# Buffer placement for the last down-projection group of the FFN: the raw weight tile of its second item and the activation operands kept for the deferred products

A Trainium2 kernel in Tile, reviewed for correctness before it was run.

## The reference

~~~python
import jax, jax.numpy as jnp
from jax import lax
import numpy as np
D_MODEL = 1024
BATCH = 1
SEQ = 512
DEPTH = 1
CHUNK = 64
HEAD_DIM = 64
H_SB = 8
H_CH = 8
W_SB = H_SB * HEAD_DIM
W_CH = H_CH * HEAD_DIM
MIX_WIDTH = W_SB + W_CH
LOOKBACK = 8
BAND = (LOOKBACK + 1) * CHUNK
REL_CLIP = 128
Q_BLOCK = 128
D_FF = 2816
PLE_DIM = 256
EPS = 1e-6
NEG_INF = -1e30
kernel_name = "hybrid_stickbreak_chunkattn_macaron_block"
def rms_norm(x, g):
    xf = x.astype(jnp.float32)
    y = xf * lax.rsqrt(jnp.mean(xf * xf, axis=-1, keepdims=True) + EPS)
    return (y * g.astype(jnp.float32)).astype(x.dtype)
def swiglu(x, w_gate, w_up, w_down):
    return (jax.nn.silu(x @ w_gate) * (x @ w_up)) @ w_down
def split_heads(t, n_heads):
    b, s, _ = t.shape
    return t.reshape(b, s, n_heads, HEAD_DIM).transpose(0, 2, 1, 3)
def merge_heads(t):
    b, h, s, d = t.shape
    return t.transpose(0, 2, 1, 3).reshape(b, s, h * d)
def stick_breaking_attention(q, k, v):
    b, h, s, d = q.shape
    nq = s // Q_BLOCK
    scale = d ** -0.5
    q_blocks = q.reshape(b, h, nq, Q_BLOCK, d).transpose(2, 0, 1, 3, 4)
    starts = jnp.arange(nq, dtype=jnp.int32) * Q_BLOCK
    key_pos = jnp.arange(s, dtype=jnp.int32)
    def one_block(args):
        q_blk, start = args
        z = jnp.einsum('bhqd,bhkd->bhqk', q_blk, k,
                       preferred_element_type=jnp.float32) * scale
        q_pos = start + jnp.arange(Q_BLOCK, dtype=jnp.int32)
        before = key_pos[None, :] < q_pos[:, None]
        log_fail = jnp.where(before, jax.nn.log_sigmoid(-z), 0.0)
        later = lax.cumsum(log_fail, axis=3, reverse=True) - log_fail
        log_a = jax.nn.log_sigmoid(z) + later
        a = jnp.where(before, jnp.exp(jnp.where(before, log_a, 0.0)), 0.0)
        return jnp.einsum('bhqk,bhkd->bhqd', a.astype(v.dtype), v)
    out = lax.map(one_block, (q_blocks, starts))
    return out.transpose(1, 2, 0, 3, 4).reshape(b, h, s, d)
def rel_bias_index():
    i = np.arange(CHUNK)[:, None]
    j = np.arange(BAND)[None, :]
    dist = i + LOOKBACK * CHUNK - j
    return jnp.asarray(np.clip(dist, -REL_CLIP, REL_CLIP) + REL_CLIP, dtype=jnp.int32)
def chunk_band_attention(q, k, v, rel_bias):
    b, h, s, d = q.shape
    nc = s // CHUNK
    scale = d ** -0.5
    qc = q.reshape(b, h, nc, CHUNK, d)
    def band(t):
        tc = t.reshape(b, h, nc, CHUNK, d)
        tp = jnp.pad(tc, ((0, 0), (0, 0), (LOOKBACK, 0), (0, 0), (0, 0)))
        return jnp.concatenate([tp[:, :, w:w + nc] for w in range(LOOKBACK + 1)], axis=3)
    kb, vb = band(k), band(v)
    bias = rel_bias.astype(jnp.float32)[:, rel_bias_index()]
    z = jnp.einsum('bhnqd,bhnkd->bhnqk', qc, kb,
                   preferred_element_type=jnp.float32) * scale + bias[None, :, None]
    slot_chunk = jnp.arange(BAND, dtype=jnp.int32) // CHUNK
    chunk_id = jnp.arange(nc, dtype=jnp.int32)
    valid = (chunk_id[:, None] + slot_chunk[None, :] - LOOKBACK) >= 0
    z = jnp.where(valid[None, None, :, None, :], z, NEG_INF)
    prob = jax.nn.softmax(z, axis=-1)
    o = jnp.einsum('bhnqk,bhnkd->bhnqd', prob.astype(vb.dtype), vb)
    return o.reshape(b, h, s, d)
def setup_inputs(seed: int = 0) -> dict:
    key = jax.random.key(seed)
    ks = jax.random.split(key, 24)
    f32 = jnp.float32
    def w(k, shape, fan_in):
        return jax.random.normal(k, shape, f32) * (fan_in ** -0.5)
    def gain(k, n):
        return 1.0 + 0.05 * jax.random.normal(k, (DEPTH, n), f32)
    return {
        "x": jax.random.normal(ks[0], (BATCH, SEQ, D_MODEL), f32),
        "p": jax.random.normal(ks[1], (DEPTH, BATCH, SEQ, PLE_DIM), f32),
        "g_ffn1_pre": gain(ks[2], D_MODEL),
        "g_ffn1_post": gain(ks[3], D_MODEL),
        "w_ffn1_gate": w(ks[4], (DEPTH, D_MODEL, D_FF), D_MODEL),
        "w_ffn1_up": w(ks[5], (DEPTH, D_MODEL, D_FF), D_MODEL),
        "w_ffn1_down": w(ks[6], (DEPTH, D_FF, D_MODEL), D_FF),
        "g_mix_pre": gain(ks[7], D_MODEL),
        "g_mix_post": gain(ks[8], D_MODEL),
        "w_in": w(ks[9], (DEPTH, D_MODEL, 3 * MIX_WIDTH), D_MODEL),
        "g_out_sb": gain(ks[10], W_SB),
        "g_out_ch": gain(ks[11], W_CH),
        "rel_bias": 0.02 * jax.random.normal(ks[12], (DEPTH, H_CH, 2 * REL_CLIP + 1), f32),
        "w_out": w(ks[13], (DEPTH, MIX_WIDTH, D_MODEL), MIX_WIDTH),
        "g_ffn2_pre": gain(ks[14], D_MODEL),
        "g_ffn2_post": gain(ks[15], D_MODEL),
        "w_ffn2_gate": w(ks[16], (DEPTH, D_MODEL, D_FF), D_MODEL),
        "w_ffn2_up": w(ks[17], (DEPTH, D_MODEL, D_FF), D_MODEL),
        "w_ffn2_down": w(ks[18], (DEPTH, D_FF, D_MODEL), D_FF),
        "w_ple_proj": w(ks[19], (DEPTH, PLE_DIM, D_MODEL), PLE_DIM),
        "w_ple_gate": w(ks[20], (DEPTH, D_MODEL, D_MODEL), D_MODEL),
        "g_ple_post": gain(ks[21], D_MODEL),
    }
def reference(x, p, g_ffn1_pre, g_ffn1_post, w_ffn1_gate, w_ffn1_up, w_ffn1_down,
              g_mix_pre, g_mix_post, w_in, g_out_sb, g_out_ch, rel_bias, w_out,
              g_ffn2_pre, g_ffn2_post, w_ffn2_gate, w_ffn2_up, w_ffn2_down,
              w_ple_proj, w_ple_gate, g_ple_post):
    h = x
    for i in range(DEPTH):
        f = swiglu(rms_norm(h, g_ffn1_pre[i]), w_ffn1_gate[i], w_ffn1_up[i], w_ffn1_down[i])
        h = h + 0.5 * rms_norm(f, g_ffn1_post[i])
        u = rms_norm(h, g_mix_pre[i])
        qkv = u @ w_in[i]
        q_a, k_a, v_a, q_b, k_b, v_b = jnp.split(
            qkv, np.cumsum([W_SB, W_SB, W_SB, W_CH, W_CH])[:5].tolist(), axis=-1)
        o_a = stick_breaking_attention(split_heads(q_a, H_SB), split_heads(k_a, H_SB),
                                       split_heads(v_a, H_SB))
        o_b = chunk_band_attention(split_heads(q_b, H_CH), split_heads(k_b, H_CH),
                                   split_heads(v_b, H_CH), rel_bias[i])
        mixed = jnp.concatenate([rms_norm(merge_heads(o_a), g_out_sb[i]),
                                 rms_norm(merge_heads(o_b), g_out_ch[i])], axis=-1)
        h = h + rms_norm(mixed @ w_out[i], g_mix_post[i])
        f = swiglu(rms_norm(h, g_ffn2_pre[i]), w_ffn2_gate[i], w_ffn2_up[i], w_ffn2_down[i])
        h = h + 0.5 * rms_norm(f, g_ffn2_post[i])
        e = (p[i] @ w_ple_proj[i]) * jax.nn.sigmoid(h @ w_ple_gate[i])
        h = h + rms_norm(e, g_ple_post[i])
    return h
_drawn_inputs = setup_inputs
def setup_inputs(seed=0):
    import zlib
    import numpy as np
    out = dict(_drawn_inputs(seed))
    spreads = {}
    factors = {'rel_bias': 8.0, 'g_ffn2_pre': 2.837, 'g_ffn2_post': 4.064, 'g_ple_post': 2.999}
    for name, (base, spread) in spreads.items():
        noise = np.random.default_rng([zlib.crc32(name.encode()), seed]).standard_normal(out[name].shape)
        drawn = base * np.exp(spread * noise) if base else spread * noise
        out[name] = __import__('jax').numpy.asarray(drawn.astype(out[name].dtype))
    for name, factor in factors.items():
        out[name] = (out[name] * factor).astype(out[name].dtype)
    return out
~~~

## The kernel before

This version deadlocked:

~~~text
DeadlockException: Deadlock detected!
Tile wy117_3674 (needed by I-3675, InstDMACopy from kernel.py::142) is waiting for a slot of tag 'wy' of pool 'wp' (bufs=1); all of that tag's slots are held by wy110_3505.
Tile wr124_3805 (needed by I-3806, InstDMACopy from kernel.py::151) is waiting for a slot of tag 'wx' of pool 'wp' (bufs=3); all of that tag's slots are held by wr123_3803, wx104_3324, wx111_3536.
Tile wr131_4396 (needed by I-4397, InstDMACopy from kernel.py::151) is waiting for a slot of tag 'wr' of pool 'wp' (bufs=2); all of that tag's slots are held by wr126_3850, wr127_3869.
If the tiles on a line above must be live at the same time, raise bufs= for their tag or give some of them another tag.
  line 1051, in kernel: with tile.TileContext(nc, schedule_with_timeline_sim=True) as tc:
~~~

Parts that the change does not touch are left out, as marked.

~~~python
from contextlib import ExitStack, contextmanager
import numpy as np
import concourse.bass as bass
import concourse.tile as tile
from concourse import mybir
from concourse._compat import with_exitstack
F32 = mybir.dt.float32
F32R = mybir.dt.float32r
I32 = mybir.dt.int32
AF = mybir.ActivationFunctionType
ALU = mybir.AluOpType
PSUM = bass.MemoryType.PSUM
P = 128
T = 512
HT = 256
D = 1024
KD = 8
DFF = 2816
KF = 22
EPS = 1e-6
LOOK = 3
RAW = 2
LAG_T = 3
LAG_AV = 5
START = 15
FILL = (2, 4, 3, 4, 3, 3, 2, 2, 4, 3, 2, 2, 3, 3, 2, 3, 4, 3, 2, 0, 4, 3, 2, 2, 2, 3, 4, 3, 4, 3, 3, 2, 3, 2, 1, 3, 3, 4, 4, 3, 2, 4, 2, 3, 3, 2, 4, 2, 3, 3, 1, 1, 1, 4, 3, 1, 3, 0, 0, 1, 0, 1, 1, 0, 1, 0, 0, 0, 0)
G_F1PRE, G_F1POST, G_MPRE, G_MPOST, G_F2PRE, G_F2POST, G_SB, G_CH = 0, 8, 16, 24, 32, 40, 48, 52
HALVES = ((0, HT), (HT, T))
PLAIN = 4
PAIRS = (KF - PLAIN) // 2
GROUPS = ((0, PLAIN), (4, 10), (10, 16), (16, 20), (20, KF))
BUILD = 3
GAPS = (("U0", 0), ("U2", 0), ("U4", 0), ("U3", 0), ("U6", 0), ("U5", 0), ("s0", 2), ("s2", 0), ("U1", 0))
ORDER = (0, 1, 2, 4, 3, 6, 5)
# ... lines 35 to 37 left out
DUP = True
ACT_SCALE = (0, 1)
B_AT, B_FIRST, NEXT_AT = 5, 0, (5, 7, 7, 7)
WARM = 9
TAIL_ROOT = 3
PLAN = (("v", 0, 0), ("v", 0, 1), ("qk", 2), ("qk", 3), ("v", 1, 0), ("qk", 4), ("qk", 5), ("qk", 6), ("v", 1, 1), ("qk", 7))
@with_exitstack
def block_kernel(ctx, tc, xT, pT, gains, ident_d, bias_d, wgu1, wst1, wd1, wdst1, wqk, wv, wo, wgu2, wst2, wd2, wdst2, wpp, wpg, gple, out):
    nc = tc.nc
    pe, act, dve, pool = nc.tensor, nc.scalar, nc.vector, nc.gpsimd
    cp = ctx.enter_context(tc.tile_pool(name="const", bufs=1))
    wp = ctx.enter_context(tc.tile_pool(name="wp", bufs=4))
    up = ctx.enter_context(tc.tile_pool(name="up", bufs=1))
    up.tile([P, 48], F32, name="place", tag="place", bufs=1)
    tp = ctx.enter_context(tc.tile_pool(name="tp", bufs=4))
    pp = ctx.enter_context(tc.tile_pool(name="pp", bufs=2, space=PSUM))
    ctx.enter_context(tc.manual_schedule(engines={mybir.EngineType.PE}))
    h = cp.tile([P, KD, T], F32, name="h")
    ident = cp.tile([P, P], F32, name="ident")
    ones = cp.tile([P, P], F32, name="ones")
    gt = cp.tile([P, 64], F32, name="gt")
    acc = cp.tile([P, T], F32, name="acc")
    Rpre = cp.tile([P, T], F32, name="Rpre")
    eps = cp.tile([P, 1], F32, name="eps")
    Rc, rq = cp.tile([P, 4], F32, name="Rc"), cp.tile([P, 8], F32, name="rq")
    Rq, nRq = rq[:, 0:4], rq[:, 4:8]
    def psum(tag, name, cols=T):
        return pp.tile([P, cols], F32, name=name, tag=tag, bufs=2)
    def tmp(name, tag):
        return tp.tile([P, T], F32, name=name, tag=f"t{tag}", bufs=1)
    def small(name):
        return tp.tile([P, 4], F32, name=name, tag=name.rstrip("01"), bufs=1)
    def gcol(base, k):
        return gt[:, base + k:base + k + 1]
    chunks = []
    def ffn_order():
        items = []
        for p in range(PAIRS):
            items.append((p,))
            for g in range(1, len(GROUPS) - 1):
                if p == (GROUPS[g][1] - PLAIN) // 2:
                    items += [(g, q) for q in range(2)]
        places = {7 * n + 2 * i: ("p", op, item) for n, item in enumerate(items) for i, op in enumerate(ORDER)}
        plain = [("d", 0, m) for m in range(KD)]
        for place, d in zip((-2, -1, 1, 3, 5), plain[3:]):
            places[place] = d
        end = 7 * len(items) + 6
        x, y = items[-2:]
        late_ops = [places.pop(7 * (len(items) - n) + 2 * i) for n in (2, 1) for i in (5, 6)]
        for n, m in enumerate((0, 1, 4, 5, 2, 3, 6, 7)):
            places[7 * len(items) - 5 + 2 * (n // 2) + n % 2 / 2 + 0.25] = ("t", 0, m)
        steps = [("e", 0, m) for m in range(3)] + [places[i] for i in sorted(places)]
        (x6, x5, y6, y5), t = late_ops, [("t", 1, m) for m in range(KD)]
        return steps, [x6, x5, *t[4:6], y6, *t[0:2], y5, *t[6:8], *t[2:4]]
    ffn_steps, ffn_rest = ffn_order()
    def ffn_chunks(w_gu, w_st, w_d, w_dst, first=0):
        chunks.extend((w_gu[c], 1024) for c in range(first, 4 + 2 * PLAIN - 4))
        for kind, a, b in ffn_steps + ffn_rest:
            if kind == "t":
                if (a, b) == (0, 0):
                    chunks.extend((w_d[KD + c], 1024) for c in range(2))
            elif kind != "p":
                chunks.append((w_d[b], PLAIN * P))
            elif len(b) == 1:
                chunks.append((w_st[b[0]], (a, b, 1024)))
            else:
                chunks.append((w_dst[b[0] - 1, b[1]], (a, b, (GROUPS[b[0]][1] - GROUPS[b[0]][0]) * P)))
    ffn_chunks(wgu1, wst1, wd1, wdst1)
    mixer_at = len(chunks)
    qk_chunks = [(wqk[g, i, j], 1024) for g in range(2) for i in range(4) for j in range(2)]
    v_chunks = [(wv[g, i, c], 1024) for g in range(2) for i in range(2) for c in range(2)]
    chunks.extend(qk_chunks[:4])
    for kind, *at in PLAN:
        if kind == "qk":
            chunks.extend(qk_chunks[2 * at[0]:2 * at[0] + 2])
        else:
            chunks.extend(v_chunks[4 * at[0] + 2 * at[1]:4 * at[0] + 2 * at[1] + 2])
    out_chunks = [(wo[g, c], 1024) for g in range(2) for c in range(4)]
    lead_chunks = [(wgu2[c], 1024) for c in range(4)]
    chunks.extend(out_chunks[:4 + B_FIRST] + lead_chunks + out_chunks[4 + B_FIRST:])
    lead_at = len(chunks) - 8 + B_FIRST
    ffn_chunks(wgu2, wst2, wd2, wdst2, 4)
    deep = set(range(mixer_at, lead_at + 8 - B_FIRST))
    ple_at = len(chunks)
    chunks.append((pT, 1024))
    chunks.extend((wpp[c], 1024) for c in range(2))
    chunks.extend((wpg[c], 1024) for c in range(8))
    deep.update(range(ple_at, len(chunks)))
    raws, splits, marks = {}, {}, {}
    tp.tile([P, 8], F32, name="pad", tag="pad", bufs=1)
    pos, n_dma, n_split = [0], [0], [0]
    SUMS = {0: ("x", (0, 0), (1, 0)), 1: ("r", (0, 1), None), 2: ("x", None, (1, 1)), 3: ("x", None, (0, 1)),
            4: ("y", (1, 1), (1, 0)), 5: ("x", None, None), 6: ("y", None, None)}
    running = {}
    def emit_dma(cuts=1, queues=(nc.sync,)):
        i = n_dma[0]
        src, n = chunks[i]
        n_dma[0] += 1
        if isinstance(n, tuple):
            op, item, n = n
            kind, block, _ = SUMS[op]
            if block is None:
                return
            r = wp.tile([P, 1024], F32, name=f"w{kind}{i}", tag=f"w{kind}", bufs={"x": 3, "y": 1, "r": RAW}[kind])
            nc.sync.dma_start(out=r[:, :n], in_=src[block[0], block[1]][:, :n])
            if kind == "r":
                raws[i] = r
            else:
                running[kind, item] = r
            return
        tag = "wx" if i in deep and (i - (ple_at if i >= ple_at else mixer_at)) % 5 < 3 else "wr"
        r = wp.tile([P, 1024], F32, name=f"wr{i}", tag=tag, bufs={"wx": 3, "wr": RAW}[tag])
        for q in range(cuts):
            queues[q % len(queues)].dma_start(out=r[:, q * n // cuts:(q + 1) * n // cuts], in_=src[:, q * n // cuts:(q + 1) * n // cuts])
        raws[i] = r
    apart = {lead_at + j: None for j in range(4)}
    def emit_split(cuts=1, between=None):
        i = n_split[0]
        src, n = chunks[i]
        n_split[0] += 1
        add = None
        if isinstance(n, tuple):
            op, item, n = n
            kind, _, add = SUMS[op]
            r = raws.pop(i) if kind == "r" else running[kind, item]
        else:
            r = raws.pop(i)
        if i in apart:
            splits[i] = apart[i]()
            for q, (hi, lo) in enumerate(zip(*splits[i])):
                split_to(hi[:], lo[:], r[:, q * T:(q + 1) * T])
            return
        if i in late:
            hi, lo = late[i]()
        else:
            hi, lo = (wp.tile([P, 1024], F32R, name=f"w{q}{i}", tag=f"w{q}", bufs=4) for q in "hl")
        for q in range(cuts):
            a, b = q * n // cuts, (q + 1) * n // cuts
            with behind("evac"):
                marks["split"] = split_to(hi[:, a:b], lo[:, a:b], r[:, a:b])
            if between is not None and q == 0:
                between()
        splits[i] = (hi, lo)
        if add is not None:
            sum_in(r[:, :n], src[add[0], add[1]][:, :n])
    def sum_in(r, block):
        pool.dma_start(out=r, in_=block, accum_op=ALU.add)
    late = {}
    def ensure(i):
        i = min(i, len(chunks) - 1)
        while n_split[0] <= i:
            while n_dma[0] < min(n_split[0] + (5 if n_dma[0] in deep else RAW), len(chunks)):
                emit_dma()
            emit_split()
    def get(look=LOOK):
        while pos[0] in apart:
            pos[0] += 1
        i = pos[0]
        pos[0] += 1
        ensure(i + look)
        return splits.pop(i)
    pending = []
    def at(n, fn):
        pending.append([n, fn])
    def mm3(ps, hi, lo, mh, ml, start, stop, skip=False):
        pe.matmul(ps, hi, mh, start=start, stop=False, skip_group_check=skip)
        pe.matmul(ps, hi, ml, start=False, stop=False, skip_group_check=skip)
        pe.matmul(ps, lo, mh, start=False, stop=stop, skip_group_check=skip)
        for item in list(pending):
            item[0] -= 1
            if item[0] == 0:
                pending.remove(item)
                item[1]()
    def chain(name, a, c0, c1, n, R, root=False):
        b0, b1 = c0 // P, c1 // P
        ps = psum("T", f"{name}_ss", 4)
        for b in range(b0, b1):
            pe.matmul(ps[:, b:b + 1], a[:, b * P:(b + 1) * P], ones[:, 0:1], start=True, stop=True)
        rsqrt(ps, b0, b1, n, R, root)
    def rsqrt(ps, b0, b1, n, R, root=False):
        x, xh, y, t1, s = (small(q) for q in ("nx", "nxh", "ny", "nt", "ns"))
        w = slice(b0, b1)
        if root:
            marks["root"] = act.activation(x[:, w], ps[:, w], AF.Sqrt, bias=eps[:], scale=1.0 / n).ins,
            dve.tensor_scalar(xh[:, w], ps[:, w], -0.5 / n, -0.5 * EPS, ALU.mult, ALU.add)
            dve.reciprocal(y[:, w], x[:, w])
        else:
            dve.tensor_scalar(x[:, w], ps[:, w], 1.0 / n, EPS, ALU.mult, ALU.add)
            dve.tensor_scalar(xh[:, w], ps[:, w], -0.5 / n, -0.5 * EPS, ALU.mult, ALU.add)
            dve.tensor_single_scalar(s[:, w].bitcast(I32), x[:, w].bitcast(I32), 1, op=ALU.logical_shift_right)
            dve.tensor_scalar(y[:, w].bitcast(I32), s[:, w].bitcast(I32), -1.0, float(0x5F3759DF), ALU.mult, ALU.add)
        for it in range(2 if root else 0, 3):
            dst = R if it == 2 else y
            if b1 - b0 > 2:
                dve.tensor_tensor(t1[:, w], y[:, w], xh[:, w], ALU.mult)
                dve.tensor_tensor(t1[:, w], t1[:, w], y[:, w], ALU.mult)
                marks["norm"] = dve.scalar_tensor_tensor(dst[:, w], t1[:, w], 1.5, y[:, w], ALU.add, ALU.mult).ins,
                continue
# ... lines 236 to 256 left out
    def add_sq(name, src, first, c0, c1):
        if first:
            act.activation(acc[:, c0:c1], src, AF.Square)
        else:
            q = tmp(f"{name}_sq", 2)
            marks["sq"] = (act.activation(q[:, c0:c1], src, AF.Square).ins,
                           dve.tensor_tensor(acc[:, c0:c1], acc[:, c0:c1], q[:, c0:c1], ALU.add).ins)
    def split_to(hi, lo, src, g=None):
        if g is None:
            a = act.copy(hi, src)
# ... lines 267 to 278 left out
    def split_h(u, k, c0, c1, gpre):
        return split_to(u[0][:, k, c0:c1], u[1][:, k, c0:c1], h[:, k, c0:c1], None if gpre is None else gcol(gpre, k))
    def squares(name, c0, c1):
        for k in range(KD):
            add_sq(f"{name}_{k}", h[:, k, c0:c1], k == 0, c0, c1)
    def both_squares(name):
        for hf, (c0, c1) in enumerate(HALVES):
            squares(f"{name}{hf}", c0, c1)
    def pre_norm(name, c0, c1, n_sum, n_bcast, root=True, then=None):
# ... lines 288 to 296 left out
    def post(name, f, c0, c1, n_sum, n_bcast, gpost, u=None, gpre=None, then=None):
        R = []
# ... lines 299 to 312 left out
    def big(name, at, dtype=F32R):
        return up.tile([P, KD, T], dtype, name=name, tag=f"u{at}")
    def new_u(name, a, b):
        return [big(f"{name}_hi", a), big(f"{name}_lo", b)]
    def ffn_lead(name, u, halves, begin):
        pl = [psum("AB"[c // 2], f"{name}_pl{c}") for c in range(4)]
        lead, go = [], []
        begin(lambda: go[0]() if go else go.append(None))
        for hf, (c0, c1) in enumerate(halves):
            for j in range(4):
                if hf == 0:
# ... lines 324 to 339 left out
    def ffn(name, u, sp, pl, go, gpre, sa, sb, fa):
        U, W = {}, {}
        def unit(nm, tag, bufs=1, dtype=F32):
            return sp.tile([P, 1024], dtype, name=f"{name}_{nm}", tag=tag, bufs=bufs)
# ... lines 344 to 347 left out
        for tag, gap in GAPS:
            if gap:
                sp.tile([P, 8 * gap], F32, name=f"{name}_gap{tag}", tag=f"gap{tag}", bufs=1)
            for q in "hl":
                unit(f"at{tag}{q}", (f"s{q}{tag[1]}" if tag[0] == "s" else f"{tag}{q}"), 1, F32R)
        def block(i, j):
            return W["un"][:, 4 * j:4 * j + 4, HT * i:HT * (i + 1)]
        def normed(i, j):
            if "un" not in W:
                W["un"] = big(f"{name}_un", fa, F32)
            for k in range(4 * j, 4 * j + 4):
                c = slice(HT * i, HT * (i + 1))
                dve.scalar_tensor_tensor(W["un"][:, k, c], h[:, k, c], gcol(gpre, k), Rpre[:, c], ALU.mult, ALU.mult)
        def operand(i, src):
            hi, lo = (half4(unit(f"U{i}{q}", f"U{i}{q}", 1, F32R)) for q in "hl")
            marks["built"] = split_to(hi, lo, src)
            U[i] = hi, lo
        def work(q):
            W[q] = half4(unit(f"w{q}", "b", 3))
            return W[q]
        def s1():
            dve.tensor_tensor(work(1), block(1, 1), block(1, 0), ALU.subtract)
            operand(2, W[1])
        def s2():
            dve.scalar_tensor_tensor(work(2), W[1], -1.0, block(0, 0), ALU.mult, ALU.subtract)
        def s4():
            dve.scalar_tensor_tensor(work(4), W[2], -1.0, block(0, 1), ALU.mult, ALU.subtract)
            operand(4, W[4])
            with behind("built"):
                operand(3, W[2])
        def s3():
            dve.tensor_tensor(work(3), block(0, 0), block(1, 0), ALU.subtract)
            operand(6, W[3])
        s, grp = {}, {}
        def s_tiles(m):
            if m < PLAIN:
                return [two(unit(f"s{q}{m}", f"s{q}{m}", 1, F32R)) for q in "hl"]
            return [two(unit(f"s{q}{m}", f"U1{q}", 1, F32R)) for q in "hl"]
        V = {op: {} for op in range(7)}
        def keep_blocks(g, r, bt):
            if r == 0:
                grp[g] = [big(f"{name}_v{q}{g}", at)[:].rearrange("p a c -> p (a c)") for q, at in enumerate((sb, fa))]
                grp[g] += [unit(f"v{tag}{g}", tag, 1, F32R) for tag in ("sh0", "sl0", "sh2")]
            v0, v1, v2, v3, v4 = grp[g]
            def entries(t, c0, n):
                return t[:, c0:c0 + 512 * n].rearrange("p (h o c) -> p h o c", h=2, o=n)
            e2 = entries(v2, 0, 2) if r == 2 else entries(v1, 2048 + 1024 * r, 2)
            e4 = entries(v1, 0, 4) if r == 2 else entries(v0, 2048 * r, 4)
            e1 = entries(v4, 0, 1) if r == 2 else entries(v3, 512 * r, 1)
            b4 = bt.rearrange("p a (t c) -> p (a t) c", t=2)
            split_to(e2[:, 0], e2[:, 1], b4[:, 0::2])
            w = half4(unit(f"vw{g}{r}", "b", 3))
            dve.tensor_tensor(w[:, 0:2], b4[:, 0::3], b4[:, 1:2].broadcast_to([P, 2, HT]), ALU.subtract)
            dve.scalar_tensor_tensor(w[:, 2], w[:, 1], -1.0, b4[:, 0], ALU.mult, ALU.subtract)
            dve.scalar_tensor_tensor(w[:, 3], w[:, 2], -1.0, b4[:, 2], ALU.mult, ALU.subtract)
            split_to(e4[:, 0], e4[:, 1], w)
            split_to(e1[:, 0], e1[:, 1], b4[:, 3:4])
            for e, ops in ((e2, (0, 1)), (e4, (6, 2, 3, 4)), (e1, (5,))):
                for i, op in enumerate(ops):
                    V[op][r] = e[:, 0, i], e[:, 1, i]
        def keep(m, b, c0=0, c1=T, t0=0, t1=2):
            g = next(g for g, (k0, k1) in enumerate(GROUPS) if k0 <= m < k1)
            if 0 < g < len(GROUPS) - 1:
                return keep_blocks(g, (m - GROUPS[g][0]) // 2, b)
            if m not in s:
                hi, lo = s_tiles(m)
                for q in range(2):
                    s[m + q] = hi[:, q, :], lo[:, q, :]
                s[m, m + 1] = hi, lo
            hi, lo = s[m, m + 1]
            return split_to(hi[:, t0:t1, c0:c1], lo[:, t0:t1, c0:c1], b[:, t0:t1, c0:c1])
        plain_b = {}
        def plain(m, pg, pu):
            if m % 2 == 0:
                plain_b[m] = two(unit(f"b{m}", "b", 3))
            b = plain_b[m - m % 2][:, m % 2, :]
            t = tmp(f"{name}_a{m}", m % 2)
            dve.tensor_tensor(t[:], pg[:], Rpre[:], ALU.mult)
            act.activation(t[:], t[:], AF.Silu)
            dve.tensor_tensor(b, pu[:], Rpre[:], ALU.mult)
            dve.tensor_tensor(b, t[:], b, ALU.mult)
            if m % 2 == 0:
                hi, lo = s_tiles(m)
                for q in range(2):
                    s[m + q] = hi[:, q, :], lo[:, q, :]
            marks["plain"] = split_to(*s[m], b)
        steps = [lambda: normed(0, 0), lambda: normed(0, 1), lambda: operand(0, block(0, 0)),
                 lambda: operand(1, block(0, 1)), lambda: normed(1, 0), lambda: normed(1, 1), s1, s2, s4, s3,
                 lambda: operand(5, block(1, 1))]
        def build():
            if steps:
                with behind("split", "norm", "plain", "built"):
                    steps.pop(0)()
        def whole():
            for c in range(2):
                plain(c, pl[2 * c], pl[2 * c + 1])
            marks.pop("built", None)
            for _ in range(2):
                build()
        if go:
            whole()
        go.append(whole)
        st, waiting, done = {}, [], {0}
        def kept(p, bt):
            m = PLAIN + 2 * p
            if any(k1 <= m for g, (_, k1) in enumerate(GROUPS) if g not in done):
                waiting.append((m, bt))
            else:
# ... lines 456 to 461 left out
        def product(op, item):
            if len(item) == 2:
                return down_product(op, item)
            p, = item
# ... lines 466 to 479 left out
            elif op == 2:
                d["y"] = sp.tile([P, T], F32, name=f"{name}_y{p}", tag="y", bufs=2)
                marks["evac"] = act.copy(d["y"][:], ps[:]).ins,
            elif op == 3:
                x = tmp(f"{name}_x{p}", 3)
                marks["evac"] = (act.copy(x[:], d["c"][:]).ins, dve.tensor_tensor(x[:], a[:], x[:], ALU.add).ins)
                d["bt"] = two(unit(f"b{PLAIN + 2 * p}", "b", 3))
                out(d["bt"][:, :, :HT], x, d["g0"])
                if p == PAIRS - 1:
# ... lines 489 to 504 left out
                preload(marks["evac"])
            ensure(pos[0] - 1 + LOOK)
        SIGNS = {0: (0, 0, ALU.add), 1: (0, 0, ALU.add), 2: (1, 1, ALU.subtract), 3: (0, 1, ALU.subtract),
                 4: (0, 1, ALU.subtract), 6: (1, 1, ALU.subtract), 5: (1, 0, ALU.add)}
        def down_product(op, item):
            g, q = item
            _, _, ps = banks(op, item)
            hi, lo = get(0)
            n = (GROUPS[g][1] - GROUPS[g][0]) // 2
            for t, k in [(t, k) for t in range(2) for k in range(2)] + [(t, k) for k in range(2, n) for t in range(2)]:
                c = slice((n * t + k) * P, (n * t + k + 1) * P)
                mm3(ps[:, t * HT:(t + 1) * HT], hi[:, c], lo[:, c], *V[op][k],
                    op < 3 and (t, k) == (0, 0), (t, k) == (1, n - 1), skip=True)
            i, n, sign = SIGNS[op]
            dst = f[:, 2 * q + 4 * n:2 * q + 4 * n + 2, HT * i:HT * (i + 1)]
            marks["evac"] = dve.tensor_tensor(dst, dst, two(ps), sign).ins,
            if op == ORDER[-1] and q == 1:
                done.add(g)
                for m, bt in waiting:
                    keep(m, bt)
                waiting.clear()
            ensure(pos[0] - 1 + LOOK)
        def out(dst, x, g):
            dve.scalar_tensor_tensor(dst, two(x), -1.0, two(g), ALU.mult, ALU.mult)
        def down(ps, w, g, c0, c1, ks=None, last=True):
            hi, lo = w
            k0, k1 = GROUPS[g]
            for k in ks or range(k0, k1):
                q = slice((k - k0) * P, (k - k0 + 1) * P)
                sh, sl = s[k]
                mm3(ps[:, c0:c1], hi[:, q], lo[:, q], sh[:, c0:c1], sl[:, c0:c1],
                    k == k0, k == k1 - 1, skip=ks is not None)
        last, begun_half = [], set()
        def last_part(hf, m):
            if not last:
                last.extend([get(), get()])
            c0, c1 = HALVES[hf]
            hi, lo = last[m // 4]
            ps = psum(("TB" if hf == 0 else "Bz")[m % 2], f"{name}_dt{m}_{hf}")
            k0, k1 = GROUPS[-1]
            for k in range(k0, k1):
                q = slice((m % 4 * 2 + k - k0) * P, (m % 4 * 2 + k - k0 + 1) * P)
                sh, sl = s[k]
                mm3(ps[:, c0:c1], hi[:, q], lo[:, q], sh[:, c0:c1], sl[:, c0:c1], k == k0, k == k1 - 1)
            dve.tensor_tensor(f[:, m, c0:c1], f[:, m, c0:c1], ps[:, c0:c1], ALU.add)
            add_sq(f"{name}_f{m}_{c0}", f[:, m, c0:c1], hf not in begun_half, c0, c1)
            begun_half.add(hf)
        def used(nm, i):
            return lambda: [unit(f"{nm}{q}", f"U{i}{q}", 1, F32R) for q in "hl"]
        base = pos[0] + 2 * (PLAIN - 2)
        n = next(n for n, step in enumerate(ffn_steps) if step[0] == "t")
        for j, i in enumerate((2, 4)):
            late[base + n + j] = used(f"last{j}", i)
        for m in range(2, PLAIN):
            pair = []
            for c in range(2):
                hi, lo = get()
                ps = psum("zA"[m % 2], f"{name}_p{m}_{c}")
                for k in range(KD):
                    mm3(ps[:], hi[:, k * P:(k + 1) * P], lo[:, k * P:(k + 1) * P],
                        u[0][:, k, :], u[1][:, k, :], k == 0, k == KD - 1)
                pair.append(ps)
            plain(m, *pair)
        for n in range(len(steps)):
            at(1 + BUILD * n, build)
        f, head = big(f"{name}_f", sa, F32), []
        for kind, x, y in ffn_steps:
            if kind == "p":
                product(x, y)
                continue
            if kind == "t":
                last_part(x, y)
                continue
            w, ps = get(), psum("BBz"[y] if kind == "e" else "zB"[y % 2], f"{name}_d{x}{y}")
            if kind == "e":
                down(ps, w, 0, 0, T, range(0, 2))
                head.append((ps, w))
                if y == 2:
                    for m, (ps, w) in enumerate(head):
                        down(ps, w, 0, 0, T, range(2, PLAIN))
                        act.copy(f[:, m, :], ps[:])
                continue
            down(ps, w, x, 0, T)
            act.copy(f[:, y, :], ps[:])
        def tail():
            for kind, x, y in ffn_rest:
                (product if kind == "p" else last_part)(x, y)
            marks.pop("evac")
            ensure(pos[0] + 3)
        return f, tail
    dve.memset(ones[:], 1.0)
    pool.memset(eps[:], EPS)
    warm = psum("T", "warm", P)
    for _ in range(WARM):
        pe.matmul(warm[:], ones[:], ones[:], start=True, stop=True)
    u = new_u("u1", 0, 1)
    def first_x():
        with behind("split"):
            marks["evac"] = split_h(u, 0, 0, T, G_F1PRE)
    for j in range(4):
        if j == 0:
            nc.sync.dma_start(out=gt[:, :56], in_=gains)
        nc.sync.dma_start(out=h[:, 2 * j, :], in_=xT[2 * j * P:(2 * j + 1) * P, :])
        if j < RAW:
            emit_dma(1 if j else 2, (nc.sync,) if j else (nc.scalar, nc.sync))
        nc.sync.dma_start(out=h[:, 2 * j + 1, :], in_=xT[(2 * j + 1) * P:(2 * j + 2) * P, :])
# ... lines 611 to 619 left out
        else:
            nc.sync.dma_start(out=ident[:], in_=ident_d)
    for base in (G_F1POST, G_F2POST):
        dve.tensor_scalar(gt[:, base:base + 8], gt[:, base:base + 8], 0.5, None, ALU.mult)
    def begin_f1(done):
        def first_squares():
# ... lines 626 to 630 left out
    with tc.tile_pool(name="s1", bufs=1, reuse_waits="tile") as sp:
# ... lines 632 to 635 left out
    with tc.tile_pool(name="mx", bufs=1, reuse_waits="tile") as mp:
        vt = {}
        qk_w = [get(3 - j) for j in range(4)]
        pq = [psum("Az"[c // 2], f"pj00{c}") for c in range(4)]
        post("q1b", f, HT, T, *Q1B, G_F1POST, um, G_MPRE, then=lambda: both_squares("nm"))
        pre_norm("nma", 0, HT, *NMA)
        pre_norm("nmb", HT, T, *NMB, then=lambda: first_heads())
        for hf, (c0, c1) in enumerate(HALVES):
            order = [(k, c) for k in range(KD) for c in range(4)]
            if hf:
# ... lines 646 to 655 left out
        def qk_out(g, i, pss):
            top, bot = slice(0, 64), slice(64, P)
            def tile_(name):
                return mp.tile([P, T], F32R, name=f"{name}{g}{i}", tag=name, bufs=2)
            qd, ql, ks = ((tile_(f"{q}0"), tile_(f"{q}1")) for q in ("qd", "ql", "ks"))
            for r, other in enumerate((bot, top)):
                pool.memset(ql[r][other, :].bitcast(F32), 0.0)
            for j, ps in enumerate(pss):
                src = ps
                if g or j:
                    src = tmp(f"qkf{g}{i}{j}", 3)
                    if j == 0:
# ... lines 668 to 670 left out
                dst = ks if j else qd
                for r, (own, other) in enumerate(((top, bot), (bot, top))):
                    act.copy(dst[r][own, :], src[own, :])
                    if j == 0 and DUP:
                        nc.scalar.dma_start(out=dst[r][other, :].bitcast(F32), in_=dst[r][own, :].bitcast(F32))
                    elif j == 0:
                        act.copy(dst[r][other, :], src[own, :])
                for r, (own, other) in enumerate(((top, bot), (bot, top))):
                    lo = ks[r][other, :] if j else ql[r][own, :]
                    dve.tensor_tensor(lo, src[own, :], dst[r][own, :].bitcast(F32), ALU.subtract)
# ... lines 681 to 697 left out
        def values(g, i, tag):
            t = mp.tile([P, 4, 4, 2, 64], F32R, name=f"v{g}{i}", tag="v", bufs=3)
# ... lines 700 to 723 left out
        def a_tile(g, hd, qi):
            return mp.tile([P, T - qi * P], F32, name=f"a{g}{hd}{qi}", tag=f"a{qi}", bufs=2)
        def weights_sb(hd, qi, qk):
            ps, w = scores(0, hd, qi, qk)
            nm = f"{hd}{qi}"
            be = mp.tile([P, T], F32, name=f"be{nm}", tag="be", bufs=2)
            fa = mp.tile([P, T], F32, name=f"fa{nm}", tag="fa", bufs=2)
# ... lines 731 to 733 left out
            for t, fill in ((fa, 1.0), (be, 0.0)):
                pool.affine_select(out=t[:, :P], in_=t[:, :P], pattern=[[1, P]], base=0, channel_multiplier=-1,
                                   compare_op=ALU.is_gt, fill=fill)
            pool.memset(a[:, 0:1], 0.0)
# ... lines 738 to 741 left out
        def weights_ch(hd, qi, qk):
            if qi == 0:
                bias_t[hd] = mp.tile([P, T], F32, name=f"bi{hd}", tag="fa", bufs=2)
# ... lines 745 to 748 left out
            zb = mp.tile([P, T], F32, name=f"zb{nm}", tag="be", bufs=2)
            a = a_tile(1, hd, qi)
            mx, sm = (mp.tile([P, 1], F32, name=f"{q}{nm}", tag=q, bufs=2) for q in ("mx", "sm"))
# ... lines 752 to 760 left out
        def turn(g, hd, j, aw):
# ... lines 762 to 765 left out
            th = mp.tile([P, T], F32R, name=f"th{g}{hd}{j}", tag="th", bufs=3)
            tl = mp.tile([P, T], F32R, name=f"tl{g}{hd}{j}", tag="tl", bufs=3)
            marks["turn"] = split_to(th[:, :w], tl[:, :w], pt[:, :w], None)
            return th, tl
        def attend(g, hd, j, th, tl):
# ... lines 771 to 781 left out
            if hd == 0:
                o_raw[g] = mp.tile([P, 4, T], F32, name=f"oraw{g}", tag="v" if g else "ob", bufs=3 if g else 1)
# ... lines 784 to 792 left out
        def norm_b(g):
            ps = bcast(f"no{g}", o_R[g], 0, T, "T")
            if g:
                halves = [mp.tile([P, 2, 2, T], F32R, name=f"oB{q}", tag=tag, bufs=n) for q, (tag, n) in enumerate((("v", 3), ("ob", 1)))]
# ... lines 797 to 804 left out
        def norm_c(g, i, rb):
            t = o_raw[g][:, i, :]
            dve.scalar_tensor_tensor(t, t, gcol(G_CH if g else G_SB, i), rb[:], ALU.mult, ALU.mult)
            marks["o"] = split_to(*o_n[g][i], t)
        pw, w_o, mix_f = {}, {}, []
        def w_out(m, ps, kk, c0, c1, start, stop):
# ... lines 811 to 832 left out
        def lead_tiles(j):
            t = [mp.tile([P, T], F32R, name=f"lead{j}{q}", tag=tags[j][q], bufs=tags[j][4]) for q in range(4)]
            return t[:2], t[2:]
        def w_out_a():
            for m in range(8):
                if m % 2 == 0:
                    w_o[m // 2, 0] = get(0)
                if m == B_AT:
                    for c in range(B_FIRST):
                        w_o[c, 1] = get(0)
                    for j in range(4):
                        apart[lead_at + j] = lambda j=j: lead_tiles(j)
                    ensure(lead_at + 1)
                    for j, mark in ((2, "out"), (3, "sq")):
# ... lines 847 to 852 left out
        def fill(n):
            for _ in range(n):
                next(work, None)
        def work_list():
            for n, (kind, *at) in enumerate(PLAN):
                yield from project(*at) if kind == "qk" else values(*at, "A" if n else "B")
            mix_f.append(big("fm", 1, F32))
            yield from w_out_a()
# ... lines 861 to 903 left out
        def prefetch(i, k):
            with behind(("qmb", k)):
                ensure(i)
        for i, k in enumerate(NEXT_AT):
            at(40, lambda i=pos[0] + i, k=k: prefetch(i, k))
        def begin_f2(done):
            post("qmb", f, HT, T, *QMB, G_MPOST, u, G_F2PRE, then=lambda: both_squares("n2"))
            pre_norm("n2a", 0, HT, *N2A)
            pre_norm("n2b", HT, T, *N2B, then=done)
        pl, go = ffn_lead("f2", u, HALVES, begin_f2)
    with tc.tile_pool(name="s2", bufs=1, reuse_waits="tile") as sp:
# ... lines 915 to 918 left out
    with tc.tile_pool(name="pl", bufs=1, reuse_waits="tile") as lp:
        e = lp.tile([P, 4, D], F32, name="e")
        ht = lp.tile([P, 4, D], F32, name="ht")
        gb = lp.tile([P, D], F32, name="gb")
        sums = lp.tile([P, 16], F32, name="sums")
# ... lines 924 to 939 left out
        def gate_out(ps, fh, tb, c0=0, c1=T, final=False, gx=None):
# ... lines 941 to 950 left out
            else:
                act.activation(q[:, c0:c1], x, AF.Square, accum_out=sq)
                if fh:
                    dve.tensor_tensor(sums[:, tb:tb + 1], sums[:, tb:tb + 1], sq, ALU.add)
            return lambda: dve.tensor_tensor(x if gx is None else gx[:, c0:c1], x, gb[:, cols], ALU.mult)
        def turn_h(tb, c):
            ps = psum("z", f"ht{tb}{c}")
# ... lines 958 to 961 left out
        for hf in range(2):
            pg = [psum("AB"[q], f"pg{hf}{q}") for q in range(2)]
            for q in range(4):
                at(18 + 4 * q, lambda t=(2 * hf + q // 2, q % 2): turn_h(*t))
            for k in range(KD):
                for q in range(2):
# ... lines 968 to 971 left out
        for tb in range(4):
            R = small("post_R")
            gx = lp.tile([P, T], F32, name=f"gx{tb}", tag="gx", bufs=2)
# ... lines 975 to 984 left out
_ARGS = ["xT", "pT", "gains", "ident", "bias", "wgu1", "wst1", "wd1", "wdst1", "wqk", "wv", "wo", "wgu2", "wst2", "wd2", "wdst2", "wpp", "wpg", "gple"]
# ... lines 986 to 994 left out
def _down(w):
    w = np.asarray(w)[0].reshape(KF, P, KD, P)
    a = np.zeros((KD + 2, P, KD * P), np.float32)
    a[:KD, :, :PLAIN * P] = w[:PLAIN].transpose(2, 1, 0, 3).reshape(KD, P, PLAIN * P)
    a[KD:] = w[GROUPS[-1][0]:].reshape(2, P, 2, 4, P).transpose(2, 1, 3, 0, 4).reshape(2, P, KD * P)
    b = np.zeros((len(GROUPS) - 2, 2, 2, 2, P, 6 * P), np.float32)
    for g, (k0, k1) in enumerate(GROUPS[1:-1]):
        t = w[k0:k1].reshape((k1 - k0) // 2, 2, P, 2, 2, 2, P).transpose(4, 3, 1, 2, 5, 0, 6)
        b[g, ..., :(k1 - k0) * P] = t.reshape(2, 2, 2, P, (k1 - k0) * P)
# ... lines 1004 to 1039 left out
def kernel(**inputs):
# ... lines 1041 to 1045 left out
    for name in _ARGS:
        a = np.ascontiguousarray(laid[name])
        arrays[f"in_{name}_dram"] = a
        args.append(nc.dram_tensor(f"in_{name}_dram", a.shape, mybir.dt.from_np(a.dtype), kind="ExternalInput").ap())
    args.append(nc.dram_tensor("out_0_dram", (T, D), F32, kind="ExternalOutput").ap())
# ... lines 1051 to 1055 left out
~~~

## The change

The last down group's products 6 and 5 are deferred into the tail, so both of its items hold their running "y" weight sum at once while tag `wy` has one buffer. The change places the second item's raw block in the `U0h` slot, which is idle once the last gate/up product 0 has run. It also moves that group's product-6 operand out of the large `v0` tile into the idle `sh2` unit. The deferred products then read only small `sp` tiles, and both large `up` slots are free before the tail.

~~~diff
--- before.py
+++ after.py
@@ -137,9 +137,12 @@
             op, item, n = n
             kind, block, _ = SUMS[op]
             if block is None:
                 return
-            r = wp.tile([P, 1024], F32, name=f"w{kind}{i}", tag=f"w{kind}", bufs={"x": 3, "y": 1, "r": RAW}[kind])
+            if i in late_raw:
+                r = late_raw[i]()
+            else:
+                r = wp.tile([P, 1024], F32, name=f"w{kind}{i}", tag=f"w{kind}", bufs={"x": 3, "y": 1, "r": RAW}[kind])
             nc.sync.dma_start(out=r[:, :n], in_=src[block[0], block[1]][:, :n])
             if kind == "r":
                 raws[i] = r
             else:
@@ -181,9 +184,9 @@
         if add is not None:
             sum_in(r[:, :n], src[add[0], add[1]][:, :n])
     def sum_in(r, block):
         pool.dma_start(out=r, in_=block, accum_op=ALU.add)
-    late = {}
+    late, late_raw = {}, {}
     def ensure(i):
         i = min(i, len(chunks) - 1)
         while n_split[0] <= i:
             while n_dma[0] < min(n_split[0] + (5 if n_dma[0] in deep else RAW), len(chunks)):
@@ -399,11 +402,19 @@
             w = half4(unit(f"vw{g}{r}", "b", 3))
             dve.tensor_tensor(w[:, 0:2], b4[:, 0::3], b4[:, 1:2].broadcast_to([P, 2, HT]), ALU.subtract)
             dve.scalar_tensor_tensor(w[:, 2], w[:, 1], -1.0, b4[:, 0], ALU.mult, ALU.subtract)
             dve.scalar_tensor_tensor(w[:, 3], w[:, 2], -1.0, b4[:, 2], ALU.mult, ALU.subtract)
-            split_to(e4[:, 0], e4[:, 1], w)
-            split_to(e1[:, 0], e1[:, 1], b4[:, 3:4])
-            for e, ops in ((e2, (0, 1)), (e4, (6, 2, 3, 4)), (e1, (5,))):
+            parts = [(e2, (0, 1)), (e4, (6, 2, 3, 4)), (e1, (5,))]
+            if g == len(GROUPS) - 2:
+                e3, e6 = entries(v0, 1536 * r, 3), entries(v4, 512 * r, 1)
+                split_to(e3[:, 0], e3[:, 1], w[:, 1:4])
+                split_to(e1[:, 0], e1[:, 1], b4[:, 3:4])
+                split_to(e6[:, 0], e6[:, 1], w[:, 0:1])
+                parts[1:2] = [(e3, (2, 3, 4)), (e6, (6,))]
+            else:
+                split_to(e4[:, 0], e4[:, 1], w)
+                split_to(e1[:, 0], e1[:, 1], b4[:, 3:4])
+            for e, ops in parts:
                 for i, op in enumerate(ops):
                     V[op][r] = e[:, 0, i], e[:, 1, i]
         def keep(m, b, c0=0, c1=T, t0=0, t1=2):
             g = next(g for g, (k0, k1) in enumerate(GROUPS) if k0 <= m < k1)
@@ -551,9 +562,11 @@
             begun_half.add(hf)
         def used(nm, i):
             return lambda: [unit(f"{nm}{q}", f"U{i}{q}", 1, F32R) for q in "hl"]
         base = pos[0] + 2 * (PLAIN - 2)
-        n = next(n for n, step in enumerate(ffn_steps) if step[0] == "t")
+        with_chunk = [step for step in ffn_steps if step[0] != "t" or step[1:] in ((0, 0), (0, 1))]
+        late_raw[base + with_chunk.index(("p", 4, (len(GROUPS) - 2, 1)))] = lambda: unit("ylast", "U0h", 1)
+        n = with_chunk.index(("t", 0, 0))
         for j, i in enumerate((2, 4)):
             late[base + n + j] = used(f"last{j}", i)
         for m in range(2, PLAIN):
             pair = []
~~~

## The check

The check is the build for the chip, then a run in the instruction-level simulator with its race detector on. The run must end, and the outputs must be finite and agree with the reference within bounds. The ways it can end:

A. it passes
B. a data race: two accesses to the same memory (SBUF, PSUM or DRAM) that nothing orders, a PSUM bank conflict among them
C. a semaphore race: a wait that different increments can meet, or an increment or clear that is not ordered with a wait and can change what the wait sees
D. deadlock or hang: instructions wait on each other for ever, whether the build finds the cycle, the simulator stops, or the run times out
E. NaN or inf turns up in an output or on the way
F. wrong values: finite, but they differ from the reference by more than the check allows
G. a read of memory that was never written or still holds another tile's data, or an access out of bounds
H. the build refuses the kernel: no space, an operand or instruction that the hardware rules do not allow, or a check of the builder such as low-precision accumulation
I. the chip stops the program with an error

## The review, before the run

**Chunk index of the redirected load.** There are 15 items. The first eight chunks are gate/up and chunks 8 to 10 are the "e" steps. Counting the sorted places gives x0 = 104, x4 = 110, y0 = 111, y1 = 113, the two "t" chunks 114 and 115, y2 = 116, y4 = 117, y3 = 118, and x6, x5, y6, y5 = 119 to 122. These match the names in the old report (`wx104`, `wy110`, `wx111`, `wy117`, `wr123`). `with_chunk` keeps `("t",0,0)` and `("t",0,1)`, which stand for the two chunks appended together. `("p", 4, (3, 1))` is therefore at index 109, and base 8 + 109 = 117. `("t",0,0)` stays at 106, so `late` still names 114 and 115. For FFN2, `base` again comes from `pos[0]`, and the closure takes `unit` from the second pool.

**`U0h` lifetime.** Its readers are the op-0 products of the nine gate/up items, the last at place 84. Chunk 117's DMA is emitted when `n_split` reaches 116, in the `ensure` after y1 at place 100. Every earlier reader precedes it in code order. `ylast` is F32 with 1024 columns and 512 are used. Its load, split 117, the accumulate DMA and split 121 touch one tracked tile.

**Old cycle.** y4 waited for `wy110`, which is freed only by split 119. Split 119's `wh` tile comes after `wh117`. `wy110` now has no competitor until FFN2.

**Other slot waits.**
- `wx` (3): `wr124` is emitted before split 120 while `wx104`, `wx111` and `wr123` hold the slots. Split 120 needs only `wx104` and a `wh` slot, neither of which depends on `wr124`. `wr125` likewise waits for split 122 or 123.
- `wh`/`wl` (4): after y2, `ensure(119)` leaves 116 to 119 live, which is four. After y4 they are 117 to 120.
- `wr` (2): 131 follows split 126 in code.
- PSUM: the product algebra below implies one accumulator per item held across ops 0, 3, 6, 5, and another across 2 and 4. The "t" steps take T/B for half 0 and B/z for half 1. `banks` is not shown, but this is consistent with two live items and two buffers per tag.

**Operands for group 3.** It has four k tiles, so r is 0 or 1. `entries(v0, 1536 * r, 3)` covers columns 0 to 3071. `entries(v4, 512 * r, 1)` covers 0 to 1023 of a 1024-column unit. `w[:, 1:4]` goes to ops 2, 3, 4 and `w[:, 0:1]` to op 6, the same assignment as the old `(6, 2, 3, 4)`. Op 5 stays in `v3`. `e4` is still built but only as a view.

**`sh2` reuse.** Group 2's `v4` is last read by op 5 of (2,1) at place 82. Group 3's blocks are kept only after `done.add(2)`, later in code. After the change `v1` is last read at y1 and `v0` at y3, both before the tail.

**Algebra and order.** With these operands M0+M1 is block (0,0). −(M2+M4)−(M0+M3) is (0,1), −M2−(M0+M3+M6) is (1,1), and M0+M3+M6+M5 is (1,0). This agrees with `SIGNS`. Deferred ops 6 and 5 touch time half 1 only. Each half-0 "t" step follows the ops that finish its columns, and the tail order does the same for half 1.

**PSUM start flags.** The start at (0,0) clears the whole bank, as the Trainium skill's "PSUM — Partial Sum Buffer" describes. The second half's first matmul therefore overwrites, and ops 3 to 6 accumulate as intended.

**Least trusted place.** The tail is the weakest point. The previous build stopped before it, so the overlap of deferred products, `um` writes and mixer prefetch has not been shown to schedule. Its constants (`Q1A`, `Q1B`) and the last pair's keep code are not shown. No cycle appears in the visible code.

Chances: A 66%, B 3%, C 1%, D 14%, E 2%, F 6%, G 4%, H 3%, I 1%.

Forecast: A

## The result

The version passed the check. It also gave the right result on a Trainium2 chip.

## Why

The earlier build decides the main point. Its report says `wy117` is waiting while `wy110` holds the only slot of tag `wy`. That slot is loaded by op 4 and last read by the split for op 6 (`6: ("y", None, None)`).

**Old cycle, in code order.** The last two items are (3,0) and (3,1). Their op-4 chunks are 110 and 117, and their deferred op-6 chunks are 119 and 121.
- The waiter is the load of chunk 117. It is emitted when `n_split` is 116, in the `ensure` after op 1 of item (3,1).
- The holder's last read is split 119, which comes later in code.
- Split 119 could not be moved ahead of the load. Its `wh`/`wl` tiles follow those of split 117 in tag order, and split 117 reads `wy117`.

Earlier items did not meet this. Op 6 of item n sits at place 7n+10, before op 4 of item n+1 at 7n+13, and is split before that load is emitted. Only the `late_ops` deferral reversed the order.

**New slot.** `lambda: unit("ylast", "U0h", 1)` takes the tile out of tag `wy`. By the product numbering, `U0` serves op 0 of the nine gate/up items. The last of these is item 12, at place 84. The load of chunk 117 comes after place 100, so every holder precedes the waiter. The load, split 117, the accumulating `sum_in` and split 121 all name one tile, so their order comes from tile tracking.

**The index.** `with_chunk` keeps two "t" steps, one for each of the two chunks appended at `(0, 0)`. Op 4 of item (3,1) is then at position 109, and 8 + 109 = 117. With every "t" step kept, steps (0,4) and (0,5) would also precede it. The key would become 119, an op-6 chunk for which `emit_dma` returns before it consults `late_raw`. Chunk 117 would go back to tag `wy`, and the old cycle would return (not run).

**The other two reported waits.** The change leaves tags `wx` and `wr` and their counts alone, and the build now succeeds, so those lines were consequences. The load of 124 is emitted when `n_split` is 121, after split 120, which frees `wx104`. The load of 131 follows split 126. Both splits were stuck behind split 117 in `wh` order.

**Operands of group 3.** The group has two k pairs, so r is 0 or 1. `entries(v0, 1536 * r, 3)` ends at column 3072 of 4096, and `entries(v4, 512 * r, 1)` ends at 1024 of 1024. The old order `(6, 2, 3, 4)` is kept: `w[:, 0:1]` goes to op 6 and `w[:, 1:4]` to ops 2, 3, 4. Passing `w[:, 0:3]` to the second group would keep every shape legal and give wrong values (not run). For this group `v4` is otherwise unused, because elsewhere only r == 2 takes a view of it. Group 2's `v4` is last read by op 5 of item (2,1), at place 82, before `done.add(g)` releases group 3's blocks.

**Not settled.** The two edits were tested only together. The report names no `u` tag, so it does not show whether moving op 6 out of `v0` was needed for the build. The move does end the reads of `v0` at op 3 of item (3,1), before the tail. Loading `ylast` without that move is not run.

## On a chip

This version also gave the right result on a Trainium2 chip, so little is open for correctness, though one right run does not cover every timing. The Trainium skill's "DMA: Bandwidth & Descriptors" says that an accumulating DMA reads its destination and writes it later with nothing holding the bytes, so the load of `ylast` must have completed before `sum_in` adds to it. In the code that order rests on the load, split 117 and `sum_in` all naming the same tile.

## The review in hindsight

The forecast was right. Two steps decided it. One was the chunk count that put op 4 of item (3,1) at 117, matching the tile name in the old report. The other was the code order behind "`wy110`, which is freed only by split 119. Split 119's `wh` tile comes after `wh117`." With the load moved to a slot whose readers all come earlier, the cycle is gone.

One statement is wrong, though harmlessly: "`wr124` is emitted before split 120". Chunks 121 and 122 are not in `deep`, so each is counted only while `n_dma` is below `n_split + RAW`, even though it loads nothing. `n_dma` passes 122 only when `n_split` is 121, and the loads of 123 to 125 then go out together, after split 120. The release of `wx104` therefore precedes the waiter in code, which makes that wait safer than the review claimed. Its argument that split 120 does not depend on `wr124` still holds, so the conclusion stands.

Naming the tail as the least trusted place was fair, since the earlier build never got past the cycle.

## What to carry to other kernels

When work is deferred past its usual place, find each single-slot buffer that the deferred step still reads, and check whether the next user's first write now comes earlier in code than that read. When a tile is moved into a borrowed slot, list the slot's last readers and confirm that they precede the new first write. If the redirection is keyed by a computed index, work the number out and match it against a tile name in a tool report. A deadlock report may list several waits; place each in code order to see which is the cause and which only queue behind it.
